# A change to a kernel

A Trainium2 kernel in Tile. Each change is traced through the code before it is run; then its result is given, and at the end why.

## The inputs

From the reference program:

~~~python
D_MODEL = 1024
BATCH = 1
SEQ = 2048
DEPTH = 1
CHUNK = 64
HEAD_DIM = 64
SGU_BLOCK = 128
A_GROUPS = 4
A_WIDTH = A_GROUPS * HEAD_DIM
B_HEADS = 6
B_WIDTH = B_HEADS * HEAD_DIM
DECAY_LORA = 64
AAA_LORA = 64
MV_LORA = 32
C_HEADS = 6
C_WIDTH = C_HEADS * HEAD_DIM
LEFT_CHUNKS = 8
BAND = (LEFT_CHUNKS + 1) * CHUNK
REL_CLIP = 256
MIX_WIDTH = A_WIDTH + B_WIDTH + C_WIDTH
A_COLS = 3 * A_WIDTH
B_SHIFT_COLS = 3 * B_WIDTH + DECAY_LORA + AAA_LORA
B_COLS = B_SHIFT_COLS + B_WIDTH
C_COLS = 4 * C_WIDTH
PROJ_COLS = A_COLS + B_COLS + C_COLS
DEEPNORM_ALPHA = (2 * DEPTH) ** 0.25
DEEPNORM_BETA = (8 * DEPTH) ** -0.25
LN_EPS = 1e-5
GN_EPS = 64e-5
kernel_name = 'hybrid_sgu_rwkv7_chunkattn_deepnorm'
_first_inputs = setup_inputs
_narrow_inputs = setup_inputs
~~~

The reference program's inputs, by name, type and shape:

~~~text
x: float32 [1, 2048, 1024]
c: float32 [1, 1024]
w_ada: float32 [1, 1024, 3072]
b_ada: float32 [1, 3072]
w_in: float32 [1, 1024, 3968]
sgu_ln_g: float32 [1, 256]
sgu_ln_b: float32 [1, 256]
w_spatial: float32 [1, 4, 128, 128]
b_spatial: float32 [1, 4, 128]
mu_shift: float32 [1, 1280]
w_decay0: float32 [1, 384]
w_decay2: float32 [1, 64, 384]
a0: float32 [1, 384]
a2: float32 [1, 64, 384]
k_k: float32 [1, 384]
k_a: float32 [1, 384]
r_k: float32 [1, 6, 64]
lnx_g: float32 [1, 384]
lnx_b: float32 [1, 384]
v0: float32 [0, 384]
v1: float32 [0, 384, 32]
v2: float32 [0, 32, 384]
rel_bias: float32 [1, 6, 513]
w_out: float32 [1, 1024, 1024]
ln_g: float32 [1, 1024]
ln_b: float32 [1, 1024]
~~~

## The kernel

This version passes the check below. Parts that the changes do not touch are left out, as marked.

~~~python
import math
from contextlib import ExitStack
import concourse.bass as bass
import concourse.tile as tile
from concourse import mybir
from concourse._compat import with_exitstack
F32 = mybir.dt.float32
F32R = mybir.dt.float32r
AF = mybir.ActivationFunctionType
ALU = mybir.AluOpType
AX = mybir.AxisListType
T = 2048
D = 1024
KT = 8
U = 512
NU = T // U
HALF = 2
C = 64
NOSYNC = mybir.DependencyInfo(mybir.DependencyClass.NoSync, mybir.DependencyReason.DATA)
NC8 = U // C
NKEY = 640
HPO = 2000
L1, L2, L3 = 1.2, 1.4, 1.6
LQ, LS, LT4, LT1 = 2.6, 1.4, 1.2, 1.0
EHALF = 0.6065306597126334 / 2
ALPHA = 2.0 ** 0.25
G_U, G_V, G_G = 0, 2, 4
G_R, G_K, G_VB, G_LO, G_GB = 6, 9, 12, 15, 16
G_Q, G_KC, G_VC, G_GC = 19, 22, 25, 28
P_C, P_BADA, P_MULO = 0, 8, 32
P_PAIR, N_PAIR = 33, 10
P_SGU = P_PAIR + 3 * N_PAIR
NPV = P_SGU + 4
K_ID, K_CENT, K_ONES, K_MASK, K_WM, K_B2, K_T0 = 0, 128, 256, 384, 512, 640, 642
NCST = 642
@with_exitstack
def kernel_body(
    ctx: ExitStack, tc: tile.TileContext,
    x: bass.AP, wada: bass.AP, win: bass.AP, wout: bass.AP, pv: bass.AP,
    cst: bass.AP, lora: bass.AP, wst: bass.AP, bsb: bass.AP, btab: bass.AP,
    lng: bass.AP, lnb: bass.AP, out: bass.AP,
):
    nc = tc.nc
    PE, V, A, G, SP = nc.tensor, nc.vector, nc.scalar, nc.gpsimd, nc.sync
    pool = ctx.enter_context(tc.tile_pool(name="sb", bufs=1))
    psum = ctx.enter_context(tc.tile_pool(name="ps", bufs=1, space=bass.MemoryType.PSUM))
    dram = ctx.enter_context(tc.tile_pool(name="dr", bufs=1, space=bass.MemoryType.DRAM))
    cnt = [0]
    def sb(shape, tag, bufs=1, dt=F32):
        cnt[0] += 1
        return pool.tile(shape, dt, tag=tag, bufs=bufs, name=f"{tag}_{cnt[0]}")
    def ps(tag, bufs, shape=(128, 512)):
        cnt[0] += 1
        return psum.tile(list(shape), F32, tag=tag, bufs=bufs, name=f"{tag}_{cnt[0]}")
    def pj():
        return ps("pj", 2)
    def at():
        return ps("at", 1)
    def rw():
        return ps("rw", 1)
    def rwp():
        return ps("rwp", 1)
    clk = [0.0]
    last_pe = [None]
    def in_order(ins, t):
        if last_pe[0] is not None:
            tc.add_manual_dep(ins, last_pe[0], NOSYNC, reason="order of the tensor engine")
        last_pe[0] = ins.name
        clk[0] += t
    def mm(o, l, r, start=True, stop=True):
        n = math.prod(r.shape[1:])
        i = PE.matmul(o, l, r, start=start, stop=stop)
        in_order(i.ins, n * (0.000417 if r.dtype == F32R else 0.00167))
    def tr(o, i, idn):
        x = PE.transpose(o, i, idn)
        in_order(x.ins, 0.00084 * i.shape[0])
    def after(t):
        return clk[0] + t
    pvt = sb([128, NPV], "pvt")
    SP.dma_start(pvt, pv)
    kc = sb([128, NCST], "kc")
    SP.dma_start(kc, cst[:, 0:NCST])
    ident = kc[:, K_ID:K_ID + 128]
    cent = kc[:, K_CENT:K_CENT + 128]
    ones_b = kc[:, K_ONES:K_ONES + 128]
# ... lines 86 to 88 left out
    thc = sb([128, 8], "thc")
    A.activation(thc, pvt[:, P_C:P_C + 8], AF.Tanh, scale=0.5)
    sc = sb([128, 8], "sc")
    V.scalar_tensor_tensor(sc, thc, 1.0, pvt[:, P_C:P_C + 8], ALU.add, ALU.mult)
    V.tensor_scalar(sc, sc, 0.5, None, ALU.mult)
    mod = sb([128, 24], "mod")
    ones1 = sb([128, 1], "ones1")
    G.memset(ones1, 1.0)
    def mod_acc(w):
        acc = sb([128, 128], "macc", bufs=2)
        V.tensor_scalar(acc, w[:, 0, :], sc[:, 0:1], None, ALU.mult)
        for k in range(1, KT):
            V.scalar_tensor_tensor(acc, w[:, k, :], sc[:, k:k + 1], acc, ALU.mult, ALU.add)
        return acc
    def mod_col(b, w, on_pe=False, acc=None):
        pm = pj()
        if on_pe:
            for k in range(KT):
                mm(pm[:, 0:1], w[:, k, :], sc[:, k:k + 1], k == 0, k == KT - 1)
        else:
            mm(pm[:, 0:1], acc or mod_acc(w), ones1)
        bias = pvt[:, P_BADA + b:P_BADA + b + 1]
        if b < 8:
            V.tensor_tensor(mod[:, b:b + 1], pm[:, 0:1], bias, ALU.add)
        else:
            V.scalar_tensor_tensor(mod[:, b:b + 1], pm[:, 0:1], 1.0, bias, ALU.add, ALU.add)
    slots = [("wl", 2), ("wl", 2), ("wh", 2), ("wh", 2), ("ns", 1), ("ar", 1), ("bk", 1), ("bt", 1),
             ("sv", 1), ("sav", 1), ("lr", 1), ("lr", 1), ("wl", 2), ("wl", 2), ("wh", 2), ("wh", 2)]
    xq0 = []
    def x_first(k0, n, tag, bufs):
        xq = sb([128, 4, 128 * n], tag, bufs=bufs)
        SP.dma_start(xq, x[0:U, k0 * 128:(k0 + n) * 128].rearrange("(i p) d -> p i d", p=128))
        for j in range(n):
            xq0.append(xq[:, :, j * 128:(j + 1) * 128])
    def h_tile(k, xk, h):
        pt = pj()
        for i in range(4):
            tr(pt[:, i * 128:(i + 1) * 128], xk[:, i, :], ident)
        hi = sb([128, U], f"hh{k}", dt=F32R)
        lo = sb([128, U], f"hl{k}", dt=F32R)
        h32 = sb([128, U], "h32", bufs=2)
        A.activation(h32, pt, AF.Identity, bias=mod[:, k:k + 1], scale=mod[:, 8 + k:9 + k])
        V.tensor_copy(hi, h32)
        V.tensor_tensor(lo, h32, hi.bitcast(F32), ALU.subtract)
        h[0].append(hi)
        h[1].append(lo)
    h0 = ([], [])
    for n in range(16):
        b = (n // 2) + 8 * (n % 2)
        tag, bufs = slots[n]
        if tag != "lr":
            w = sb([128, KT, 128], tag, bufs=bufs)
        elif n == 10:
            w2 = sb([128, 2, KT, 128], tag, bufs=bufs)
            w = w2[:, 0]
        else:
            w = w2[:, 1]
        SP.dma_start(w, wada[b])
        if n in (0, 4):
            x_first(n // 2, 2, "gb", 2)
        elif n in (7, 9, 11, 13):
            x_first((n + 1) // 2, 1, "gate" if n < 10 else "gateb", 2)
        mod_col(b, w, n % 3 == 2)
        if n % 2:
            h_tile(n // 2, xq0[n // 2], h0)
    omu = sb([128, 40], "omu")
    V.tensor_scalar(omu[:, 0:34], pvt[:, P_MULO:P_MULO + 34], -1.0, 1.0, ALU.mult, ALU.add)
    hp = sb([128, 3, 6], "hp")
    for p in range(3):
        b = P_PAIR + p * N_PAIR
        V.tensor_scalar(hp[:, p, 0:1], pvt[:, b + 3:b + 4], 0.5, None, ALU.mult)
        V.tensor_scalar(hp[:, p, 1:2], pvt[:, b + 4:b + 5], 0.5, None, ALU.mult)
        V.tensor_scalar(hp[:, p, 2:3], pvt[:, b + 5:b + 6], 0.5, None, ALU.mult)
        V.tensor_scalar(hp[:, p, 3:4], pvt[:, b + 5:b + 6], -1.0, None, ALU.mult)
        V.tensor_scalar(hp[:, p, 4:5], pvt[:, b + 6:b + 7], 0.5, None, ALU.mult)
        V.tensor_scalar(hp[:, p, 5:6], pvt[:, b + 6:b + 7], -0.5, 1.0, ALU.mult, ALU.add)
    lora_t = sb([128, 384], "lora")
    SP.dma_start(lora_t, lora)
    smask = sb([128, U], "smask")
    G.memset(smask, 1.0)
# ... lines 169 to 174 left out
    kcar = [dram.tile([128, U], F32, tag=f"kcar{p}", name=f"kcar{p}") for p in range(3)]
    vcar = [dram.tile([128, U], F32, tag=f"vcar{p}", name=f"vcar{p}") for p in range(3)]
    ydr = [[dram.tile([128, U], F32, tag=f"y{m}_{u}", name=f"y{m}_{u}") for u in range(NU)] for m in range(KT)]
    done = set()
    held = {}
    def room(tag, bufs):
        return held.get(tag, 0) < bufs
    def take(tag):
        held[tag] = held.get(tag, 0) + 1
    def free(*tags):
        for t in tags:
            held[t] -= 1
    def until(*keys):
        while not all(k in done for k in keys):
            yield None
    def next_h(u):
        h = ([], [])
        xq = []
        def step(k):
            if k % 2 == 0:
                xq[:] = [sb([128, 4, 256], "wr", bufs=2)]
                SP.dma_start(xq[0], x[u * U:(u + 1) * U, k * 128:(k + 2) * 128].rearrange("(i p) d -> p i d", p=128))
            h_tile(k, xq[0][:, :, (k % 2) * 128:(k % 2 + 1) * 128], h)
            if k == KT - 1:
                hcur[:] = [h]
        return step
    hcur = [h0]
    def split_w(src):
        wr = sb([128, KT, 128], "wr", bufs=2)
        SP.dma_start(wr, src)
        wl = sb([128, KT, 128], "wl", bufs=2, dt=F32R)
        wh = sb([128, KT, 128], "wh", bufs=2, dt=F32R)
        G.tensor_scalar(wh, wr, 1.0, 1.0, ALU.mult, ALU.mult)
        G.tensor_tensor(wl, wr, wh.bitcast(F32), ALU.subtract)
        return wh, wl
    def proj(g, evac, key, tag=None, bufs=1, then=None):
        while tag and not room(tag, bufs):
            yield None
        if tag:
            take(tag)
        hh, hl = hcur[0]
        wh, wl = split_w(win[g])
        pt = pj()
        for k in range(KT):
            mm(pt, wh[:, k, :], hh[k], k == 0, False)
            mm(pt, wh[:, k, :], hl[k], False, False)
            mm(pt, wl[:, k, :], hh[k], False, k == KT - 1)
            if then:
                then(k)
            if k < KT - 1:
                yield clk[0]
        got[key] = evac(pt)
        while accs:
            b, acc = accs.pop(0)
            mod_col(b, None, acc=acc)
        ready[key] = after(1.5)
        done.add(key)
        yield clk[0]
    got, ready = {}, {}
    def need(*keys):
        yield from until(*keys)
        yield max(ready[k] for k in keys)
    def mixer(slot, mucol, tag, bufs):
        def ev(pt):
            m = pvt[:, mucol:mucol + 1]
            o = sb([128, U], tag, bufs=bufs)
            A.activation(o, pt, AF.Copy, scale=omu[:, mucol - P_MULO:mucol - P_MULO + 1])
            V.scalar_tensor_tensor(o[:, 1:U], pt[:, 0:U - 1], m, o[:, 1:U], ALU.mult, ALU.add)
            V.scalar_tensor_tensor(o[:, 0:1], lastc[:, slot:slot + 1], m, o[:, 0:1], ALU.mult, ALU.add)
            V.tensor_copy(lastc[:, slot:slot + 1], pt[:, U - 1:U])
            return o
        return ev
    def gater(tag, bufs):
        def ev(pt):
            o = sb([128, U], tag, bufs=bufs)
            A.activation(o, pt, AF.Tanh, scale=0.5)
            V.scalar_tensor_tensor(o, o, 1.0, pt, ALU.add, ALU.mult)
            return o
        return ev
    def copier(tag, bufs, scale=1.0):
        def ev(pt):
            o = sb([128, U], tag, bufs=bufs)
            A.activation(o, pt, AF.Copy, scale=scale)
            return o
        return ev
    def spread(cols, pt, tag, bufs=1):
        big = sb([128, 4, 2, 64], tag, bufs=bufs)
        V.tensor_copy(big, cols.rearrange("p (i h) -> p i h", h=2).unsqueeze(3).to_broadcast([128, 4, 2, 64]))
        for i in range(4):
            tr(pt[:, i * 128:(i + 1) * 128], big[:, i].rearrange("p h d -> p (h d)"), ident)
        return pt
    def store_y(m, u, o):
        SP.dma_start(ydr[m][u], o)
        done.add(("y", m, u))
    HS = [slice(0, 64), slice(64, 128)]
    OS = [slice(64, 128), slice(0, 64)]
    c3 = lambda ap: ap.rearrange("p (c t) -> p c t", t=C)
    def rwkv_prep(p, u, before):
        yield after(1.5)
        yield from need(("lo", u), ("k", p, u), ("r", p, u), ("v", p, u))
        lo, k, r, v = (got[n] for n in (("lo", u), ("k", p, u), ("r", p, u), ("v", p, u)))
        b = P_PAIR + p * N_PAIR
        col = lambda i: pvt[:, b + i:b + i + 1]
# ... lines 278 to 282 left out
        A.activation(thz, pz, AF.Tanh, bias=hcol(0), scale=0.5)
# ... lines 284 to 287 left out
        A.activation(tha, pa, AF.Tanh, bias=hcol(1), scale=0.5)
        V.tensor_scalar(thz, thz, 1.0, None, ALU.add)
        ls = sb([128, U], "rc", bufs=2)
# ... lines 291 to 297 left out
        A.activation(e2, ls, AF.Exp, scale=EHALF)
        sq = sb([128, U], "rc", bufs=2)
        A.activation(sq, k, AF.Square, scale=col(5))
        yield after(3.5)
        pn = rwp()
        for i in range(4):
            mm(pn[:, 2 * i:2 * i + 2], sq[:, i * 128:(i + 1) * 128], bo2)
        rn = sb([128, 8], "rn", bufs=2)
# ... lines 306 to 308 left out
        prn = spread(rn, rwp(), "rd")
# ... lines 310 to 314 left out
        t2 = sb([128, U], "rc", bufs=2)
# ... lines 316 to 319 left out
        gb = sb([128, NC8, 2, C], "gb", bufs=2)
        for c0 in range(0, NC8, 4):
# ... lines 322 to 332 left out
        nd = dram.tile([4, NC8, 32, 32], F32, tag="nd", bufs=2, name=f"nd_{p}_{u}")
        td = dram.tile([32, 32, 32], F32, tag="td", bufs=2, name=f"td_{p}_{u}")
# ... lines 335 to 343 left out
        A.activation(kf, tha, AF.Identity, bias=hcol(5), scale=hcol(4))
# ... lines 345 to 347 left out
        rk = sb([128, U], "rc", bufs=2)
# ... lines 349 to 352 left out
        bon = sb([128, U], "bon", bufs=2)
# ... lines 354 to 360 left out
        p, u, gb, ns, ti, td = (s[n] for n in ("p", "u", "gb", "ns", "ti", "td"))
# ... lines 362 to 403 left out
    def rwkv_late(s):
        bk, ar, gb, v = s["bk"], s["ar"], s["gb"], s["v"]
        lr = sb([128, NC8, 2, 2, C], "lr")
        def lr_part(h, c0):
            A.copy(lr[HS[h], c0:c0 + 4, h], ar[HS[h], c0:c0 + 4])
        lr_part(0, 0)
        lr_part(1, 0)
        for c0 in range(0, NC8, 4):
# ... lines 412 to 424 left out
        for h in range(2):
            q = HS[h]
            yield after(1.6)
            lr_part(h, 4)
            pt = rwp()
            for c in range(NC8):
                tr(pt[:, c * C:(c + 1) * C], bk[q, c].rearrange("p s t -> p (s t)"), ident[q, q])
            if h == 0:
                A.copy(bt[:, 0].rearrange("p c t -> p (c t)"), pt)
            else:
                A.copy(bt[0:64, 1].rearrange("p c t -> p (c t)"), pt[64:128])
                A.copy(bt[64:128, 1].rearrange("p c t -> p (c t)"), pt[0:64])
        sv = sb([128, 2, NC8, C], "sv")
        sav = sb([128, 2, NC8, C], "sav")
        yield after(1.3)
        pv_ps = rwp()
        for i in range(4):
            mm(pv_ps[:, i * 128:(i + 1) * 128], v[:, i * 128:(i + 1) * 128], cent)
        pv4 = pv_ps.rearrange("p (i h d) -> p i h d", i=4, h=2)
        for h in range(2):
            o = OS[h]
            for e in range(2):
                A.copy(sv[o, h].rearrange("p (i e) d -> p i e d", e=2)[:, :, e, :], pv4[64 * e:64 * e + 64, :, h, :])
            G.tensor_copy(sav[o, h], sv[o, h])
        free("bv_in")
        s.update(lr=lr, bt=bt, sv=sv, sav=sav, late=after(1.5))
    def rwkv_chain(s):
        p, lr, bt, sv, sav, tt, pend = (s[n] for n in ("p", "lr", "bt", "sv", "sav", "tt", "pend"))
        gb = s["gb"]
        yield max(s["at"], s["late"])
        for h in range(2):
            V.tensor_copy(sv[HS[h], h, 0, :], state[p][HS[h]])
        yield after(1.0)
        py = rw()
        s["py"] = py
        for c in range(NC8):
            pr1 = ps("rc", 1)
            sp = sb([128, C], "sp", bufs=2)
            for h in range(2):
                q = HS[h]
                mm(pr1[q, 0:64], lr[:, c, h, 0, :], sv[:, h, c, :])
                A.activation(sp[q], sv[q, h, c, :], AF.Copy, scale=pend[q, c:c + 1])
            rhs = sb([128, C], "rhs", bufs=2)
            V.tensor_copy(rhs, pr1[:, 0:64])
            yield after(L1)
            for h in range(2):
                mm(pr1[HS[h], 64:128], tt[HS[h], c, :], rhs[HS[h]])
            for h in range(2):
                V.tensor_copy(sav[HS[h], h, c, :], pr1[HS[h], 64:128])
            yield after(L2)
            for h in range(2):
                mm(pr1[HS[h], 128:192], bt[:, h, c, :], sav[:, h, c, :])
            for h in range(2):
                q = HS[h]
                dst = sv[q, h, c + 1, :] if c + 1 < NC8 else state[p][q]
                V.scalar_tensor_tensor(dst, pr1[q, 128:192], pend[q, c:c + 1], sp[q], ALU.mult, ALU.add)
            for h in range(2):
                q = HS[h]
                mm(py[q, c * C:(c + 1) * C], sv[:, h, c, :], lr[:, c, h, 1, :], True, False)
                mm(py[q, c * C:(c + 1) * C], sav[q, h, c, :], gb[q, c, 1, :], False, True)
            yield after(L3)
    def rwkv_post(s):
        p, u, py, bon = (s[n] for n in ("p", "u", "py", "bon"))
        yield from need(("gb", p, u))
        gs = got["gb", p, u]
        b = P_PAIR + p * N_PAIR
        col = lambda i: pvt[:, b + i:b + i + 1]
        yg = sb([128, U], "pg")
        A.activation(yg, py, AF.Copy, scale=col(8))
        sq = sb([128, U], "pq")
        A.activation(sq, py, AF.Square)
        yield after(3.0)
        pn = rw()
        for i in range(4):
            mm(pn[:, 2 * i:2 * i + 2], sq[:, i * 128:(i + 1) * 128], bo2)
        rn = sb([128, 8], "rn2", bufs=2)
        rsq(rn, pn[:, 0:8], 1.0 / 64, 64e-5)
        yield after(5.0)
        prn = spread(rn, rw(), "pq")
        V.tensor_tensor(yg, yg, prn, ALU.mult)
        V.scalar_tensor_tensor(yg, yg, col(9), bon, ALU.add, ALU.add)
        V.scalar_tensor_tensor(gs, yg, 0.5, gs, ALU.mult, ALU.mult)
        store_y(2 + p, u, gs)
        free("gateb")
    half_m = sb([128, 8], "half_m")
    G.memset(half_m, -0.5)
    def rsq(o, src, mul, eps):
        V.tensor_scalar(o, src, mul, eps, ALU.mult, ALU.add)
        G.tensor_tensor(o, o, half_m[:, 0:o.shape[1]], ALU.pow)
    def attn_unit(p, u):
        keys = [(n, p, u) for n in ("ck", "cv", "cq", "cg")]
        bias = []
        for hh in range(2):
            bias.append(sb([128, NKEY], "bias", bufs=2))
            SP.dma_start(bias[hh], btab[2 * p + hh])
        yield from need(*keys)
        k, v, q, gs = (got[n] for n in keys)
        pt = at()
        for i in range(4):
            tr(pt[:, i * 128:(i + 1) * 128], v[:, i * 128:(i + 1) * 128], ident)
        vt = sb([128, 4, 128], "vt", bufs=3)
        A.copy(vt.rearrange("p i d -> p (i d)"), pt)
        kp = None
        if u > 0:
            kp = sb([128, U], "ck_in", bufs=3), sb([128, 4, 128], "vt", bufs=3)
            SP.dma_start(kp[0], kcar[p])
            SP.dma_start(kp[1].rearrange("p i d -> p (i d)"), vcar[p])
        if u < NU - 1:
            SP.dma_start(kcar[p], k)
            SP.dma_start(vcar[p], vt.rearrange("p i d -> p (i d)"))
        rs = sb([128, 8], "rs", bufs=2)
        def blocks(i):
            b = [(kp, j) for j in range(i, 4)] if u > 0 else []
            return b + [((k, vt), j) for j in range(0, i + 1)]
        def scores(i, h):
            bl = blocks(i)
            nb = len(bl)
            off = 128 * (5 - nb)
            qq = slice(64 * h, 64 * h + 64)
            s = ps("sc", 1, (128, NKEY))
            n = 0
            while n < nb:
                src, j = bl[n]
                m = 1
                while n + m < nb and bl[n + m][0][0] is src[0] and (n + m) < 4:
                    m += 1
                if n >= 4:
                    m = nb - n
                mm(s[:, n * 128:(n + m) * 128], q[qq, i * 128:(i + 1) * 128], src[0][qq, j * 128:(j + m) * 128])
                n += m
            pe = sb([128, NKEY], "pexp", bufs=2)
            nm = sb([128, 2], "nm", bufs=4)
            V.tensor_tensor_reduce(pe[:, 0:nb * 128], s[:, 0:nb * 128], bias[h][:, off:NKEY], -1.0, 3e38,
                                   ALU.add, ALU.min, nm[:, 0:1])
            A.activation(pe[:, 0:nb * 128], pe[:, 0:nb * 128], AF.Exp, bias=nm[:, 0:1], scale=-1.0,
                         accum_out=rs[:, 2 * i + h:2 * i + h + 1])
            return pe
        yield after(0.5)
        steps = [(i, h) for i in range(4) for h in range(2)]
        pe, t_pe = scores(0, 0), after(LQ)
        pts = []
        for n, (i, h) in enumerate(steps):
            bl = blocks(i)
            nb = len(bl)
            yield after(LS)
            if n < 7:
                nxt, t_nxt = scores(*steps[n + 1]), after(LQ)
            yield t_pe
            pT = sb([128, 5, 128], "pT", bufs=2)
            for n0 in range(0, nb, 4):
                m = min(4, nb - n0)
                if n0:
                    yield after(LT4)
                pt = at()
                for b in range(m):
                    tr(pt[:, b * 128:(b + 1) * 128], pe[:, (n0 + b) * 128:(n0 + b + 1) * 128], ident)
                dst = pT[:, n0:n0 + m, :].rearrange("p n q -> p (n q)")
                if m == 4:
                    A.copy(dst, pt[:, 0:m * 128])
                else:
                    V.tensor_copy(dst, pt[:, 0:m * 128])
            pts.append(pT)
            pe, t_pe = nxt, t_nxt
            if h == 0:
                continue
            yield after(LT1)
            po = at()
            for b in range(nb):
                src, j = bl[b]
                for hh in range(2):
                    mm(po[64 * hh:64 * hh + 64, 0:128], src[1][:, j, 64 * hh:64 * hh + 64], pts[hh][:, b, :], b == 0, b == nb - 1)
            pts = []
            gi = gs[:, i * 128:(i + 1) * 128]
            V.scalar_tensor_tensor(gi, po[:, 0:128], 0.5, gi, ALU.mult, ALU.mult)
        ri = sb([128, 8], "ri", bufs=2)
        V.reciprocal(ri, rs)
        yield after(1.5)
        pri = spread(ri, at(), "tmp", 2)
        V.tensor_tensor(gs, gs, pri, ALU.mult)
        store_y(5 + p, u, gs)
        free("ck_in", "cv_in", "cq_in", "gate")
    def sgu_unit(j, u):
        keys = [(n, j, u) for n in ("av", "au", "ag")]
        yield from need(*keys)
        v, uu_t, gs = (got[n] for n in keys)
        pt = at()
        for i in range(4):
            mm(pt[:, i * 128:(i + 1) * 128], v[:, i * 128:(i + 1) * 128], cent)
        sq = sb([128, U], "tmp", bufs=2)
        A.activation(sq, pt, AF.Square)
        rn = sb([128, 8], "rna", bufs=2)
        V.tensor_reduce(rn, sq.rearrange("p (n d) -> p n d", d=64), AX.X, ALU.add)
        rsq(rn, rn, 1.0 / 64, 1e-5)
        vn = sb([128, 4, 2, 64], "tmp", bufs=2)
        V.tensor_tensor(vn.rearrange("p i g d -> p (i g) d"), pt.rearrange("p (n d) -> p n d", d=64),
                        rn.unsqueeze(2).to_broadcast([128, 8, 64]), ALU.mult)
        yield after(7.0)
        pt = at()
        for i in range(4):
            for g in range(2):
                mm(pt[64 * g:64 * g + 64, i * 128:(i + 1) * 128], vn[:, i, g, :], wsm[:, 2 * j + g, :])
        s = sb([128, U], "tmp", bufs=2)
        V.scalar_tensor_tensor(s.rearrange("p (i t) -> p i t", i=4), pt.rearrange("p (i t) -> p i t", i=4),
                               pvt[:, P_SGU + j:P_SGU + j + 1],
                               bst[:, j, :].unsqueeze(1).to_broadcast([128, 4, 128]), ALU.mult, ALU.add)
        G.tensor_tensor(s, s, uu_t, ALU.mult)
# ... lines 631 to 649 left out
    def gate_cols(b0):
        for b in (b0, b0 + 1):
            w = sb([128, KT, 128], "wr", bufs=2)
            SP.dma_start(w, wada[b])
            acc = mod_acc(w)
            accs.append((b, acc))
# ... lines 656 to 660 left out
            def lo_ev(pt):
                lo = mixer(0, P_MULO, "lo", 2)(pt)
                A.activation(lo[0:64], lo[0:64], AF.Tanh)
                return lo
# ... lines 665 to 685 left out
    ORDER = [["B0", "C0", "B1", "C1", "A0", "B2", "C2", "A1"]] * 3 + [["B0", "C0", "B1", "C1", "B2", "A0", "C2", "A1"]]
    uorder = [(int(w[1]), u) for u in range(NU) for w in ORDER[u] if w[0] == "B"]
    def prepare():
        for n, (p, u) in enumerate(uorder):
            if n > 1:
                yield from until(("post",) + uorder[n - 2])
            yield from rwkv_prep(p, u, uorder[n - 1] if n else None)
            if n:
                yield from until(("chain",) + uorder[n - 1])
            yield from rwkv_late(unit[p, u])
            done.add(("late", p, u))
    def solves():
        for p, u in uorder:
            yield from until(("sent", p, u))
            yield from rwkv_solve(unit[p, u])
            done.add(("solved", p, u))
    def chains():
        for p, u in uorder:
            yield from until(("late", p, u), ("solved", p, u))
            yield from rwkv_chain(unit[p, u])
            done.add(("chain", p, u))
            yield from rwkv_post(unit[p, u])
            done.add(("post", p, u))
    def mixers():
        for u in range(NU):
            for w in ORDER[u]:
                if w[0] == "C":
                    yield from attn_unit(int(w[1]), u)
                elif w[0] == "A":
                    yield from sgu_unit(int(w[1]), u)
        done.add("mixed")
# ... lines 717 to 742 left out
    def split_out(n, k2, homes):
        wr = sb([128, 2, U], "wr", bufs=2)
        SP.dma_start(wr, wout[:, k2:k2 + 2, n * 512:(n + 1) * 512])
        for k in (k2, k2 + 1):
            hi, lw = homes[2 * k], homes[2 * k + 1]
            A.copy(hi, wr[:, k - k2, :])
            (V if k % 2 else G).tensor_tensor(lw, wr[:, k - k2, :], hi.bitcast(F32), ALU.subtract)
            wo[n, k] = hi, lw
    g1 = []
    def early_out():
        yield from until(("late",) + uorder[-1], ("solved",) + uorder[-1])
        g1.append(sb([128, D], "ns"))
        for n0 in range(2):
# ... lines 756 to 762 left out
        homes = []
        for tag, bufs in (("bk", 1), ("gb", 2)):
            t = sb([128, 2, U], tag, bufs=bufs, dt=F32R)
            homes += [t[:, 0], t[:, 1]]
        for tag, bufs in (("bk_in", 2), ("br_in", 2), ("bv_in", 2), ("rc", 2), ("ra", 1), ("rb", 1), ("rd", 1), ("e1", 1)):
            homes += [sb([128, U], tag, bufs=bufs, dt=F32R) for _ in range(bufs)]
        for k2 in range(0, KT, 2):
# ... lines 770 to 772 left out
    def outputs():
        yield from projections()
        homes = []
        for k in range(KT):
            homes += [sb([128, U], f"hh{k}", dt=F32R), sb([128, U], f"hl{k}", dt=F32R)]
        yield from until("wo1")
        for k2 in range(0, KT, 2):
            split_out(0, k2, homes)
        lng_t, lnb_t = [], []
        open_t = []
        def matmuls(t, order):
            u, i = t // 4, t % 4
            yield from until(*[("y", m, u) for m in range(KT)])
            yr = sb([128, KT, 128], "wr", bufs=2)
            for k in range(KT):
                SP.dma_start(yr[:, k, :], ydr[k][u][:, i * 128:(i + 1) * 128])
            yh = sb([128, KT, 128], "wh", bufs=2, dt=F32R)
            yl = sb([128, KT, 128], "wl", bufs=2, dt=F32R)
            V.tensor_copy(yh, yr)
            V.tensor_tensor(yl, yr, yh.bitcast(F32), ALU.subtract)
            if t < 2:
                xt = [sb([128, 512], "lo" if t else "h32", bufs=2) for _ in range(2)]
            else:
                xt = [sb([128, 512], tag, bufs=3) for tag in ("ck_in", "vt")]
            stt = sb([128, 2, 6], "bns", bufs=2)
            row = slice(t * 128, (t + 1) * 128)
            for n in range(2):
                SP.dma_start(xt[n], x[row, n * 512:(n + 1) * 512])
            open_t.append((row, xt, stt))
            yield clk[0]
            for n in order:
                cs = slice(n * 512, (n + 1) * 512)
                pt = pj()
                for k in range(KT):
                    woh, wol = wo[n, k]
                    mm(pt, yh[:, k, :], woh, k == 0, False)
                    mm(pt, yh[:, k, :], wol, False, False)
                    mm(pt, yl[:, k, :], woh, False, k == KT - 1)
                    yield clk[0]
                V.tensor_tensor(pt, pt, g1[0][:, cs], ALU.mult)
                V.scalar_tensor_tensor(xt[n], xt[n], ALPHA, pt, ALU.mult, ALU.add)
                V.bn_stats(stt[:, n, :], xt[n])
        def finish():
            row, xt, stt = open_t.pop(0)
            mv = sb([128, 2], "mv", bufs=2)
            V.bn_aggr(mv, stt.rearrange("p a b -> p (a b)"))
            rstd = sb([128, 2], "rstd", bufs=2)
            rsq(rstd[:, 0:1], mv[:, 1:2], 1.0, 1e-5)
            V.scalar_tensor_tensor(rstd[:, 1:2], mv[:, 0:1], -1.0, rstd[:, 0:1], ALU.mult, ALU.mult)
            for n in range(2):
                cs = slice(n * 512, (n + 1) * 512)
                A.activation(xt[n], xt[n], AF.Identity, bias=rstd[:, 1:2], scale=rstd[:, 0:1])
                V.tensor_tensor(xt[n], xt[n], lng_t[n], ALU.mult)
                G.tensor_tensor(xt[n], xt[n], lnb_t[0][:, cs], ALU.add)
                SP.dma_start(out[row, cs], xt[n])
        for t in range(T // 128):
            yield from matmuls(t, (1, 0))
            if t == 1:
                yield from until("mixed")
                lnb_t.append(sb([128, D], "ar"))
                SP.dma_start(lnb_t[0], lnb.partition_broadcast(128))
                for n in range(2):
                    lng_t.append(sb([128, 512], "cq_in", bufs=2))
                    SP.dma_start(lng_t[n], lng[n * 512:(n + 1) * 512].partition_broadcast(128))
                finish()
            if t:
                finish()
    drive([(chains(), 3 * HPO), (solves(), 2 * HPO), (prepare(), HPO), (mixers(), 0), (early_out(), 0), (outputs(), 0)])
def _layout(inp):
    import numpy as np
    f = lambda n: np.asarray(inp[n])
    x = f("x")[0]
    wada = np.ascontiguousarray(f("w_ada")[0].reshape(8, 128, 24, 128).transpose(2, 1, 0, 3))
    win = np.ascontiguousarray(f("w_in")[0].reshape(8, 128, 31, 128).transpose(2, 1, 0, 3))
    wout = np.ascontiguousarray(f("w_out")[0].reshape(8, 128, 1024).transpose(1, 0, 2))
    pv = np.zeros((128, NPV), np.float32)
    pv[:, P_C:P_C + 8] = f("c")[0].reshape(8, 128).T
    pv[:, P_BADA:P_BADA + 24] = f("b_ada")[0].reshape(24, 128).T
    mu = f("mu_shift")[0]
    pv[:, P_MULO] = mu[1152:1280]
    for p in range(3):
        s = slice(128 * p, 128 * p + 128)
        cols = [mu[0:384][s], mu[384:768][s], mu[768:1152][s]]
        cols += [f(n)[0].reshape(-1)[s] for n in ("w_decay0", "a0", "k_k", "k_a", "r_k", "lnx_g", "lnx_b")]
        for i, cc in enumerate(cols):
            pv[:, P_PAIR + p * N_PAIR + i] = cc
    for j in range(2):
        s = slice(128 * j, 128 * j + 128)
        pv[:, P_SGU + j] = f("sgu_ln_g")[0][s]
        pv[:, P_SGU + 2 + j] = f("sgu_ln_b")[0][s]
    cst = np.zeros((128, NCST + 256), np.float32)
    i = np.arange(128)
    same = (i[:, None] // 64) == (i[None, :] // 64)
    cst[:, K_ID:K_ID + 128] = np.eye(128)
    cst[:, K_CENT:K_CENT + 128] = np.eye(128) - same / 64.0
    cst[:, K_ONES:K_ONES + 128] = same
    sidx, tidx = i[:, None] % 64, np.arange(64)[None, :]
    cst[:, K_MASK:K_MASK + 64] = sidx < tidx
    cst[:, K_MASK + 64:K_MASK + 128] = sidx <= tidx
    cst[:, K_WM:K_WM + 128] = i[:, None] <= i[None, :]
    t0 = np.zeros((128, 8, 32), np.float32)
    for pp in range(128):
        for j in range(8):
            t0[pp, j, (pp // 32) * 8 + j] = 1.0
    cst[:, K_T0:K_T0 + 256] = t0.reshape(128, 256)
    cst[:64, K_B2] = 1.0
    cst[64:, K_B2 + 1] = 1.0
    lora = np.concatenate([f("w_decay2")[0], f("a2")[0]], axis=0)
    wst = np.ascontiguousarray(f("w_spatial")[0].transpose(2, 0, 1))
    bsb = np.ascontiguousarray(np.repeat(f("b_spatial")[0], 64, axis=0).reshape(2, 128, 128).transpose(1, 0, 2))
    qi, ki = np.arange(128)[:, None], np.arange(640)[None, :]
    idx = np.clip(qi + 512 - ki, -256, 256) + 256
    dead = ((qi < 64) & (ki >= 576)) | ((qi >= 64) & (ki < 64))
    btab = np.ascontiguousarray(np.where(dead[None], np.float32(-1e30), f("rel_bias")[0][:, idx]))
    return dict(x=x, wada=wada, win=win, wout=wout, pv=pv, cst=cst, lora=lora, wst=wst, bsb=bsb, btab=btab,
                lng=f("ln_g")[0], lnb=f("ln_b")[0])
_INS = ["x", "wada", "win", "wout", "pv", "cst", "lora", "wst", "bsb", "btab", "lng", "lnb"]
def kernel(**inputs):
    import numpy as _np
    import concourse.bacc as _bacc
    import concourse.tile as _tile
    from concourse.bass_utils import run_bass_kernel_spmd as _run
    nc = _bacc.Bacc("TRN2", target_bir_lowering=False, num_devices=1)
    laid = _layout(inputs)
    arrays, args = {}, []
    for name in _INS:
        a = _np.ascontiguousarray(laid[name])
        arrays[f"in_{name}_dram"] = a
        args.append(nc.dram_tensor(f"in_{name}_dram", a.shape, mybir.dt.from_np(a.dtype), kind="ExternalInput").ap())
    args.append(nc.dram_tensor("out_0_dram", (T, D), F32, kind="ExternalOutput").ap())
    with _tile.TileContext(nc, schedule_with_timeline_sim=True) as tc:
        kernel_body(tc, *args)
    r = _run(nc, [arrays], core_ids=[0])
    return r.results[0]["out_0_dram"].reshape(1, T, D)
~~~

## The check

Each version is built for the chip and then run in the instruction-level simulator with its race detector on. The run must end, and the outputs must be finite and agree with the reference within bounds. A version can fail by a data race, a semaphore race, a deadlock, NaN or inf, wrong values, a read of memory that it has not written, or a refusal by the build. The simulator fills memory that was never written with NaN and refuses most reads of bytes that still belong to an earlier tile. Tile gives a tile its slot at its first write; tiles of one tag take their slots in the order in which the code first writes them, while other ready work may be reordered; a deadlock over slots is found when the kernel is built. The race detector takes semaphore waits and drains, with what follows from them, as order. Queue order serves between TensorE's matmuls and transposes, except in the row-tile case below; on another engine it does not order a compute instruction's write after an earlier compute instruction's read, whatever the distance. It also counts as data races, when nothing orders them, two engines on one PSUM bank and 32-partition quadrant, reads included; two matmuls from different row tiles of one tiling mode into one bank and quadrant; and two Pool instructions in which different Q7 cores both read or both write the same 16 partitions, the cores being counted from each operand's start partition. A wait on an engine's compute instruction covers its earlier compute instructions. Most reads of SBUF or PSUM bytes last written under another tensor's name are refused, padding included.

## Change 1, to the kernel above

~~~diff
--- before.py
+++ after.py
@@ -36,7 +36,7 @@
 @with_exitstack
 def kernel_body(
     ctx: ExitStack, tc: tile.TileContext,
-    x: bass.AP, wada: bass.AP, win: bass.AP, wout: bass.AP, pv: bass.AP,
+    x: bass.AP, xt: bass.AP, wada: bass.AP, win: bass.AP, wout: bass.AP, pv: bass.AP,
     cst: bass.AP, lora: bass.AP, wst: bass.AP, bsb: bass.AP, btab: bass.AP,
     lng: bass.AP, lnb: bass.AP, out: bass.AP,
 ):
@@ -56,8 +56,6 @@
         return ps("pj", 2)
     def at():
         return ps("at", 1)
-    def rw():
-        return ps("rw", 1)
     def rwp():
         return ps("rwp", 1)
     clk = [0.0]
@@ -114,20 +112,12 @@
             V.scalar_tensor_tensor(mod[:, b:b + 1], pm[:, 0:1], 1.0, bias, ALU.add, ALU.add)
     slots = [("wl", 2), ("wl", 2), ("wh", 2), ("wh", 2), ("ns", 1), ("ar", 1), ("bk", 1), ("bt", 1),
              ("sv", 1), ("sav", 1), ("lr", 1), ("lr", 1), ("wl", 2), ("wl", 2), ("wh", 2), ("wh", 2)]
-    xq0 = []
-    def x_first(k0, n, tag, bufs):
-        xq = sb([128, 4, 128 * n], tag, bufs=bufs)
-        SP.dma_start(xq, x[0:U, k0 * 128:(k0 + n) * 128].rearrange("(i p) d -> p i d", p=128))
-        for j in range(n):
-            xq0.append(xq[:, :, j * 128:(j + 1) * 128])
-    def h_tile(k, xk, h):
-        pt = pj()
-        for i in range(4):
-            tr(pt[:, i * 128:(i + 1) * 128], xk[:, i, :], ident)
+    def h_tile(k, u, h):
+        h32 = sb([128, U], "h32", bufs=2)
+        SP.dma_start(h32, xt[k * 128:(k + 1) * 128, u * U:(u + 1) * U])
         hi = sb([128, U], f"hh{k}", dt=F32R)
         lo = sb([128, U], f"hl{k}", dt=F32R)
-        h32 = sb([128, U], "h32", bufs=2)
-        A.activation(h32, pt, AF.Identity, bias=mod[:, k:k + 1], scale=mod[:, 8 + k:9 + k])
+        A.activation(h32, h32, AF.Identity, bias=mod[:, k:k + 1], scale=mod[:, 8 + k:9 + k])
         V.tensor_copy(hi, h32)
         V.tensor_tensor(lo, h32, hi.bitcast(F32), ALU.subtract)
         h[0].append(hi)
@@ -144,13 +134,9 @@
         else:
             w = w2[:, 1]
         SP.dma_start(w, wada[b])
-        if n in (0, 4):
-            x_first(n // 2, 2, "gb", 2)
-        elif n in (7, 9, 11, 13):
-            x_first((n + 1) // 2, 1, "gate" if n < 10 else "gateb", 2)
         mod_col(b, w, n % 3 == 2)
         if n % 2:
-            h_tile(n // 2, xq0[n // 2], h0)
+            h_tile(n // 2, 0, h0)
     omu = sb([128, 40], "omu")
     V.tensor_scalar(omu[:, 0:34], pvt[:, P_MULO:P_MULO + 34], -1.0, 1.0, ALU.mult, ALU.add)
     hp = sb([128, 3, 6], "hp")
@@ -189,12 +175,8 @@
             yield None
     def next_h(u):
         h = ([], [])
-        xq = []
         def step(k):
-            if k % 2 == 0:
-                xq[:] = [sb([128, 4, 256], "wr", bufs=2)]
-                SP.dma_start(xq[0], x[u * U:(u + 1) * U, k * 128:(k + 2) * 128].rearrange("(i p) d -> p i d", p=128))
-            h_tile(k, xq[0][:, :, (k % 2) * 128:(k % 2 + 1) * 128], h)
+            h_tile(k, u, h)
             if k == KT - 1:
                 hcur[:] = [h]
         return step
@@ -455,10 +437,26 @@
         for h in range(2):
             V.tensor_copy(sv[HS[h], h, 0, :], state[p][HS[h]])
         yield after(1.0)
-        py = rw()
-        s["py"] = py
+        b = P_PAIR + p * N_PAIR
+        yg = sb([128, U], "pg")
+        sq = sb([128, U], "pq")
+        def outputs(c, pr1):
+            for h in range(2):
+                q = HS[h]
+                o = pr1[q, 256 + (c % 4) * C:256 + (c % 4 + 1) * C]
+                mm(o, sv[:, h, c, :], lr[:, c, h, 1, :], True, False)
+                mm(o, sav[q, h, c, :], gb[q, c, 1, :], False, True)
+            if c % 4 == 3:
+                cs = slice((c - 3) * C, (c + 1) * C)
+                A.activation(yg[:, cs], pr1[:, 256:512], AF.Copy, scale=pvt[:, b + 8:b + 9])
+                A.activation(sq[:, cs], pr1[:, 256:512], AF.Square)
         for c in range(NC8):
-            pr1 = ps("rc", 1)
+            if c:
+                outputs(c - 1, pr1)
+                if c % 4 == 0:
+                    yield after(L3)
+            if c % 4 == 0:
+                pr1 = ps("rc", 1)
             sp = sb([128, C], "sp", bufs=2)
             for h in range(2):
                 q = HS[h]
@@ -478,29 +476,23 @@
                 q = HS[h]
                 dst = sv[q, h, c + 1, :] if c + 1 < NC8 else state[p][q]
                 V.scalar_tensor_tensor(dst, pr1[q, 128:192], pend[q, c:c + 1], sp[q], ALU.mult, ALU.add)
-            for h in range(2):
-                q = HS[h]
-                mm(py[q, c * C:(c + 1) * C], sv[:, h, c, :], lr[:, c, h, 1, :], True, False)
-                mm(py[q, c * C:(c + 1) * C], sav[q, h, c, :], gb[q, c, 1, :], False, True)
             yield after(L3)
+        outputs(NC8 - 1, pr1)
+        s.update(yg=yg, sq=sq)
     def rwkv_post(s):
-        p, u, py, bon = (s[n] for n in ("p", "u", "py", "bon"))
+        p, u, yg, sq, bon = (s[n] for n in ("p", "u", "yg", "sq", "bon"))
         yield from need(("gb", p, u))
         gs = got["gb", p, u]
         b = P_PAIR + p * N_PAIR
         col = lambda i: pvt[:, b + i:b + i + 1]
-        yg = sb([128, U], "pg")
-        A.activation(yg, py, AF.Copy, scale=col(8))
-        sq = sb([128, U], "pq")
-        A.activation(sq, py, AF.Square)
         yield after(3.0)
-        pn = rw()
+        pn = rwp()
         for i in range(4):
             mm(pn[:, 2 * i:2 * i + 2], sq[:, i * 128:(i + 1) * 128], bo2)
         rn = sb([128, 8], "rn2", bufs=2)
         rsq(rn, pn[:, 0:8], 1.0 / 64, 64e-5)
         yield after(5.0)
-        prn = spread(rn, rw(), "pq")
+        prn = spread(rn, rwp(), "pq")
         V.tensor_tensor(yg, yg, prn, ALU.mult)
         V.scalar_tensor_tensor(yg, yg, col(9), bon, ALU.add, ALU.add)
         V.scalar_tensor_tensor(gs, yg, 0.5, gs, ALU.mult, ALU.mult)
@@ -536,64 +528,79 @@
         def blocks(i):
             b = [(kp, j) for j in range(i, 4)] if u > 0 else []
             return b + [((k, vt), j) for j in range(0, i + 1)]
-        def scores(i, h):
+        def scores(i):
             bl = blocks(i)
             nb = len(bl)
+            s = ps("sc", 1, (128, 1536))
+            seg = ([], [])
+            for h in range(2):
+                base = 0 if not h else 1536 - nb * 128
+                cuts = [4] if not h else [nb - 4]
+                n = 0
+                while n < nb:
+                    m = 1
+                    while n + m < nb and bl[n + m][0][0] is bl[n][0][0] and n + m not in cuts:
+                        m += 1
+                    seg[h].append((h, base + n * 128, n, m))
+                    n += m
+            a0, a1 = seg
+            if nb == 5:
+                order = [a0[0], a1[0]] + a0[1:-1] + a1[1:-1] + [a0[-1], a1[-1]]
+            else:
+                order = [z for pair in zip(a0, a1) for z in pair]
+            for h, c0, n, m in order:
+                qq = slice(64 * h, 64 * h + 64)
+                src, j = bl[n]
+                mm(s[:, c0:c0 + m * 128], q[qq, i * 128:(i + 1) * 128], src[0][qq, j * 128:(j + m) * 128])
+            return s
+        def softmax(i, h, s):
+            nb = len(blocks(i))
             off = 128 * (5 - nb)
-            qq = slice(64 * h, 64 * h + 64)
-            s = ps("sc", 1, (128, NKEY))
-            n = 0
-            while n < nb:
-                src, j = bl[n]
-                m = 1
-                while n + m < nb and bl[n + m][0][0] is src[0] and (n + m) < 4:
-                    m += 1
-                if n >= 4:
-                    m = nb - n
-                mm(s[:, n * 128:(n + m) * 128], q[qq, i * 128:(i + 1) * 128], src[0][qq, j * 128:(j + m) * 128])
-                n += m
+            c0 = 0 if not h else 1536 - nb * 128
             pe = sb([128, NKEY], "pexp", bufs=2)
             nm = sb([128, 2], "nm", bufs=4)
-            V.tensor_tensor_reduce(pe[:, 0:nb * 128], s[:, 0:nb * 128], bias[h][:, off:NKEY], -1.0, 3e38,
+            V.tensor_tensor_reduce(pe[:, 0:nb * 128], s[:, c0:c0 + nb * 128], bias[h][:, off:NKEY], -1.0, 3e38,
                                    ALU.add, ALU.min, nm[:, 0:1])
             A.activation(pe[:, 0:nb * 128], pe[:, 0:nb * 128], AF.Exp, bias=nm[:, 0:1], scale=-1.0,
                          accum_out=rs[:, 2 * i + h:2 * i + h + 1])
             return pe
         yield after(0.5)
-        steps = [(i, h) for i in range(4) for h in range(2)]
-        pe, t_pe = scores(0, 0), after(LQ)
-        pts = []
-        for n, (i, h) in enumerate(steps):
+        s = scores(0)
+        pe = [softmax(0, h, s) for h in range(2)]
+        t_pe = after(LQ)
+        for i in range(4):
             bl = blocks(i)
             nb = len(bl)
-            yield after(LS)
-            if n < 7:
-                nxt, t_nxt = scores(*steps[n + 1]), after(LQ)
             yield t_pe
-            pT = sb([128, 5, 128], "pT", bufs=2)
-            for n0 in range(0, nb, 4):
-                m = min(4, nb - n0)
-                if n0:
+            if i < 3:
+                s = scores(i + 1)
+            pT = sb([128, 2, 5, 128], "pT")
+            nxt = []
+            for h in range(2):
+                pt = at()
+                m = min(4, nb)
+                for b in range(m):
+                    tr(pt[:, b * 128:(b + 1) * 128], pe[h][:, b * 128:(b + 1) * 128], ident)
+                A.copy(pT[:, h, 0:m, :].rearrange("p n q -> p (n q)"), pt[:, 0:m * 128])
+                if h == 0 or nb < 5:
                     yield after(LT4)
+                if h == 0 and i < 3 and nb < 5:
+                    nxt.append(softmax(i + 1, 0, s))
+            if nb == 5:
+                yield after(LT4)
                 pt = at()
-                for b in range(m):
-                    tr(pt[:, b * 128:(b + 1) * 128], pe[:, (n0 + b) * 128:(n0 + b + 1) * 128], ident)
-                dst = pT[:, n0:n0 + m, :].rearrange("p n q -> p (n q)")
-                if m == 4:
-                    A.copy(dst, pt[:, 0:m * 128])
-                else:
-                    V.tensor_copy(dst, pt[:, 0:m * 128])
-            pts.append(pT)
-            pe, t_pe = nxt, t_nxt
-            if h == 0:
-                continue
+                for h in range(2):
+                    tr(pt[:, h * 128:(h + 1) * 128], pe[h][:, 512:640], ident)
+                V.tensor_copy(pT[:, :, 4, :], pt[:, 0:256].rearrange("p (h q) -> p h q", h=2))
+            if i < 3:
+                nxt += [softmax(i + 1, h, s) for h in range(len(nxt), 2)]
+                pe, t_pe = nxt, after(LQ)
             yield after(LT1)
             po = at()
             for b in range(nb):
                 src, j = bl[b]
-                for hh in range(2):
-                    mm(po[64 * hh:64 * hh + 64, 0:128], src[1][:, j, 64 * hh:64 * hh + 64], pts[hh][:, b, :], b == 0, b == nb - 1)
-            pts = []
+                for h in range(2):
+                    mm(po[64 * h:64 * h + 64, 0:128], src[1][:, j, 64 * h:64 * h + 64], pT[:, h, b, :], b == 0, b == nb - 1)
             gi = gs[:, i * 128:(i + 1) * 128]
             V.scalar_tensor_tensor(gi, po[:, 0:128], 0.5, gi, ALU.mult, ALU.mult)
         ri = sb([128, 8], "ri", bufs=2)
@@ -791,14 +798,14 @@
             V.tensor_copy(yh, yr)
             V.tensor_tensor(yl, yr, yh.bitcast(F32), ALU.subtract)
             if t < 2:
-                xt = [sb([128, 512], "lo" if t else "h32", bufs=2) for _ in range(2)]
+                xr = [sb([128, 512], "lo" if t else "h32", bufs=2) for _ in range(2)]
             else:
-                xt = [sb([128, 512], tag, bufs=3) for tag in ("ck_in", "vt")]
+                xr = [sb([128, 512], tag, bufs=3) for tag in ("ck_in", "vt")]
             stt = sb([128, 2, 6], "bns", bufs=2)
             row = slice(t * 128, (t + 1) * 128)
             for n in range(2):
-                SP.dma_start(xt[n], x[row, n * 512:(n + 1) * 512])
-            open_t.append((row, xt, stt))
+                SP.dma_start(xr[n], x[row, n * 512:(n + 1) * 512])
+            open_t.append((row, xr, stt))
             yield clk[0]
             for n in order:
                 cs = slice(n * 512, (n + 1) * 512)
@@ -810,10 +817,10 @@
                     mm(pt, yl[:, k, :], woh, False, k == KT - 1)
                     yield clk[0]
                 V.tensor_tensor(pt, pt, g1[0][:, cs], ALU.mult)
-                V.scalar_tensor_tensor(xt[n], xt[n], ALPHA, pt, ALU.mult, ALU.add)
-                V.bn_stats(stt[:, n, :], xt[n])
+                V.scalar_tensor_tensor(xr[n], xr[n], ALPHA, pt, ALU.mult, ALU.add)
+                V.bn_stats(stt[:, n, :], xr[n])
         def finish():
-            row, xt, stt = open_t.pop(0)
+            row, xr, stt = open_t.pop(0)
             mv = sb([128, 2], "mv", bufs=2)
             V.bn_aggr(mv, stt.rearrange("p a b -> p (a b)"))
             rstd = sb([128, 2], "rstd", bufs=2)
@@ -821,10 +828,10 @@
             V.scalar_tensor_tensor(rstd[:, 1:2], mv[:, 0:1], -1.0, rstd[:, 0:1], ALU.mult, ALU.mult)
             for n in range(2):
                 cs = slice(n * 512, (n + 1) * 512)
-                A.activation(xt[n], xt[n], AF.Identity, bias=rstd[:, 1:2], scale=rstd[:, 0:1])
-                V.tensor_tensor(xt[n], xt[n], lng_t[n], ALU.mult)
-                G.tensor_tensor(xt[n], xt[n], lnb_t[0][:, cs], ALU.add)
-                SP.dma_start(out[row, cs], xt[n])
+                A.activation(xr[n], xr[n], AF.Identity, bias=rstd[:, 1:2], scale=rstd[:, 0:1])
+                V.tensor_tensor(xr[n], xr[n], lng_t[n], ALU.mult)
+                G.tensor_tensor(xr[n], xr[n], lnb_t[0][:, cs], ALU.add)
+                SP.dma_start(out[row, cs], xr[n])
         for t in range(T // 128):
             yield from matmuls(t, (1, 0))
             if t == 1:
@@ -884,9 +891,9 @@
     idx = np.clip(qi + 512 - ki, -256, 256) + 256
     dead = ((qi < 64) & (ki >= 576)) | ((qi >= 64) & (ki < 64))
     btab = np.ascontiguousarray(np.where(dead[None], np.float32(-1e30), f("rel_bias")[0][:, idx]))
-    return dict(x=x, wada=wada, win=win, wout=wout, pv=pv, cst=cst, lora=lora, wst=wst, bsb=bsb, btab=btab,
+    return dict(x=x, xt=np.ascontiguousarray(x.T), wada=wada, win=win, wout=wout, pv=pv, cst=cst, lora=lora, wst=wst, bsb=bsb, btab=btab,
                 lng=f("ln_g")[0], lnb=f("ln_b")[0])
-_INS = ["x", "wada", "win", "wout", "pv", "cst", "lora", "wst", "bsb", "btab", "lng", "lnb"]
+_INS = ["x", "xt", "wada", "win", "wout", "pv", "cst", "lora", "wst", "bsb", "btab", "lng", "lnb"]
 def kernel(**inputs):
     import numpy as _np
     import concourse.bacc as _bacc
~~~

### Trace

1. The hunks, in order.
- Signature, `_layout`, `_INS`: new DRAM input `xt` = `x.T`, shape [1024, 2048].
- `rw()` removed: PSUM tag `rw` (one bank) goes.
- `x_first` removed; `h_tile` DMAs `xt` into `h32` (bufs 2) and activates in place, without a `pj` tile or transposes.
- Start-up loop and `next_h`: pass `u`; the `gb`, `gate`, `gateb`, `wr` staging loads go.
- `rwkv_chain`: outputs move into columns 256:512 of `pr1` (tag `rc`, now one tile per four chunks); `yg` (`pg`) and `sq` (`pq`) are filled here.
- `rwkv_post`: `pn` and `prn` move to tag `rwp`.
- `attn_unit`: `s` becomes [128, 1536] and holds both heads; `softmax` is split off; `pT` becomes [128, 2, 5, 128], bufs 1.
- `matmuls`, `finish`: local `xt` renamed `xr`.

2. Does PSUM still fit? Before: `pj` 2, `at` 1, `rw` 1, `rwp` 1, `rc` 1, `sc` 2 (640 fp32 = 2560 B) = 8 banks. After: `pj` 2, `at` 1, `rwp` 1, `rc` 1, `sc` 3 (6144 B) = 8 banks. In SBUF, `pT` is 5120 B in one buffer against 2 × 2560 B before. The printed tags fit.

3. `h_tile`. For k=0, u=0 the DMA reads `xt[0:128, 0:512]`; for k=7, u=3 it reads `xt[896:1024, 1536:2048]`, in bounds. Feature index on partitions, tokens on the free axis, as the transposes gave. The DMA writes all of `h32` before `A.activation(h32, h32, ...)` reads it. Its bias and scale `mod[:, k]`, `mod[:, 8+k]` are written at n=2k and n=2k+1, before the call at odd n. The removed transposes carried only waits for their own `xq` and `pt`. Tile k+2 of `h32` needs the release of tile k, whose readers write `hh{k}`, `hl{k}` after matmuls already issued when `then(k)` runs. No cycle arises there.

4. `rwkv_chain`, by hand. c=0: new `pr1`; columns 0:64, 64:128, 128:192 are written and read. c=1: `outputs(0, pr1)` writes 256:320. c=4: `outputs(3, pr1)` writes 448:512, then ScalarE reads `pr1[:, 256:512]` into `yg[:, 0:256]` and `sq[:, 0:256]`; only then is the next `pr1` taken. After the loop `outputs(7, pr1)` fills 256:512 of `yg` and `sq`. All 256 columns on both partition halves are written before the read.

5. Do the shared-bank `start` flags spoil a sum? The Trainium skill, "PSUM — Partial Sum Buffer", states that a first matmul clears the written-bits of the bank on its quadrants and leaves the data. The only two-matmul group is `mm(o, sv..., True, False)` followed directly by `mm(o, sav..., False, True)`, with no yield between and `in_order` chaining them. The h=1 group writes quadrants 2 and 3 only. Finished columns keep their values.

6. Row tiles in `pr1`. `sav[q, ...]` and `tt[HS[h], ...]` start at partition 64h and write `pr1[q, ...]`: row tile 0 reaches quadrants 0 and 1, row tile 64 reaches quadrants 2 and 3. They never meet in a quadrant. ScalarE, VectorE and TensorE accesses of the one tile are serialised per bank by Tile.

7. `rwp` shared between `prepare` and `chains`. In `rwkv_post`, `pn` is read by `rsq`'s `V.tensor_scalar` before `yield after(5.0)`, and `prn` is read by `V.tensor_tensor(yg, yg, prn, ...)` with no yield. In the printed part of `rwkv_late`, `pt` and `pv_ps` are copied out before the next yield. Tag `pq`: `big` follows the four matmuls that read `sq`. The reader of `prn` in `rwkv_prep`, and any remaining use of `rw` in `rwkv_solve` or `early_out`, are left out.

8. `scores`, u=0. nb = i+1. Head 0 writes 0:nb·128, bank 0. Head 1 writes 1536−nb·128:1536, that is 1408:1536 at i=0 and 1024:1536 at i=3, bank 2. One segment per head; `zip` issues both. The two heads use different banks.

9. `scores`, u≥1, where nb=5 for every i. Head 1 has base 896 and a cut at 1; head 0 has a cut at 4.
- i=0: a0 = 0:512, 512:640; a1 = 896:1024, 1024:1408, 1408:1536. Order: 0:512 (h0), 896:1024 (h1), 1024:1408 (h1), 512:640 (h0), 1408:1536 (h1).
- i=1: a0 = 0:384, 384:512, 512:640; a1 = 896:1024, 1024:1280, 1280:1536.
- i=3: a0 = 0:128, 128:512, 512:640; a1 = 896:1024, 1024:1536.
No matmul crosses a bank edge, and every column that `softmax` reads (0:640, 896:1536) is written. Bank 1 (columns 512:1024) receives `a1[0]` and `a0[-1]` on every trip.

10. Are those two writes from different row tiles, and does anything order them? The line is `mm(s[:, c0:c0 + m * 128], q[qq, ...], src[0][qq, ...])` with `qq = slice(64 * h, 64 * h + 64)`. The Trainium skill, "TensorE: Matmul & The Clock Gate", states that the row of the tile position comes from the operands' start partition, and that matmuls in distinct row groups run concurrently. So `a1[0]` is row tile 64 and `a0[-1]` is row tile 0, both with K=64 and M=128, one tiling mode, both writing all four quadrants. Between them stand only further score matmuls. `in_order` adds a `NOSYNC` edge, which is queue order, and Tile gives two TensorE writes within one tile queue order only. The waits of `a0[-1]` are on `q`, `k` and the readers of the previous `s`; none of these follows `a1[0]`. The check does not accept queue order across row tiles, and disjoint columns do not help, since the unit is bank and quadrant. Before the change each head had its own `s` tile, and the second head's matmuls waited for `tensor_tensor_reduce` to release the slot; that wait between the heads is gone. The pair is unordered from unit (p=0, u=1), i=0 onward.

11. Slots in the new attention loop. `pexp` has 2 slots, both held by `pe`. With nb<5, `softmax(i+1, 0, s)` needs the slot of `pe[0]`, whose transposes are already issued. With nb=5 both new tiles come after `tr(..., pe[h][:, 512:640], ...)`. `scores(i+1)` follows both reads of the old `s`. `po` reads `pT[:, h, b, :]` for b<nb: blocks 0:m come from `A.copy`, block 4 from `V.tensor_copy`. The `po` groups sit in separate quadrant pairs. Slots and first reads are in order.

12. The rename to `xr` is consistent in `matmuls` and `finish`; the inner `outputs` is local to `rwkv_chain`.

13. Weighing. Steps 2 to 8, 11 and 12 close on printed lines, apart from the omitted part noted in step 7. Step 10 holds on every schedule once u=1 is reached: two matmuls of different row tiles write bank 1 of `s` with no semaphore between them. The u=0 work before it shows no fault. The forecast is that the build succeeds and the race detector reports this PSUM bank conflict as a data race.

Verdict before the run: it fails with a data race (chance of passing: 17 in 100).

### Result

The version failed with a data race.

~~~text
PsumBankConflict: PSUM bank conflict (core 0): PE WRITE(sc_694_3841) and the earlier PE WRITE(sc_694_3841) both use PSUM bank 5, partitions 0-31, and nothing orders them: the earlier instruction is PE instruction #1798 and engine PE is only synchronized with PE instructions through #1768. PSUM collision: two Tensor Engine matmuls from different row tiles (stationary operands at SBUF partitions 64 and 0, tiling mode 64x128) write the same PSUM bank quadrant (partitions 0-127 and 0-127) without ordering. The PE array runs different row tiles of one tiling mode concurrently; on trn2 this is NRT error 1004 (PSUM_COLLISION) at 4 or more fp32 columns per matmul and silently wrong sums at 1-2 columns.
Prior Instruction I-3843 :  PE Matmult out=[dt.float32@sc_694_3841_set+896:[[1536, 128], [1, 128]]] in=[dt.float32@ck_in_691_3829_set+32768:[[512, 64], [1, 128]], dt.float32@cq_in_671_3696_set+32768:[[512, 64], [1, 128]]] start_tensor_calc=True stop_tensor_calc=True tile_size=(64, 128) tile_position=(64, 0) 
Current Instruction I-3845 :  PE Matmult out=[dt.float32@sc_694_3841_set+512:[[1536, 128], [1, 128]]] in=[dt.float32@ck_in_642_3522_set:[[512, 64], [1, 128]], dt.float32@cq_in_671_3696_set:[[512, 64], [1, 128]]] start_tensor_calc=True stop_tensor_calc=True tile_size=(64, 128) tile_position=(0, 0) 
~~~

## Trying a fix

Step 10 found this fault. In `sc_694_3841`, I-3843 (offset 896, stationary at partition 64) is `a1[0]` and I-3845 (offset 512, partition 0) is `a0[-1]`; PE #1798 lies past the covered #1768. A repair must put another engine's wait between these two bank-1 writes.

~~~diff
--- before.py
+++ after.py
@@ -546,5 +546,5 @@
             a0, a1 = seg
             if nb == 5:
-                order = [a0[0], a1[0]] + a0[1:-1] + a1[1:-1] + [a0[-1], a1[-1]]
+                order = [a0[-1], a1[-1]] + a0[1:-1] + a1[1:-1] + [a0[0], a1[0]]
             else:
                 order = [z for pair in zip(a0, a1) for z in pair]
@@ -552,4 +552,6 @@
                 qq = slice(64 * h, 64 * h + 64)
                 src, j = bl[n]
+                if c0 == 896:
+                    V.tensor_copy(s[:, 896:897], s[:, 512:513])
                 mm(s[:, c0:c0 + m * 128], q[qq, i * 128:(i + 1) * 128], src[0][qq, j * 128:(j + m) * 128])
             return s
~~~

The copy reads column 512, so it waits for `a0[-1]`; `a1[0]` overwrites column 896, so it waits for the copy. That orders the row tiles by semaphores. Scores stay the same, since every segment is a single matmul and clearing bits leaves data. No slot or bank is added, and only nb=5 reaches column 896. The remaining risk is a later fault that this first one hid, in u≥1 or in left-out lines. Chance of passing: 85 in 100.

The patched version passed the check.

The run confirms that the patch closes the conflict on the simulator; the patched version was not run on a chip. The patch cures the fault: the copy reads what `a0[-1]` wrote and writes a column that `a1[0]` overwrites, so TensorE waits on VectorE between the two row tiles. It gives up the overlap of those two matmuls and keeps both heads in one `s`. The fix section says that a repair must put another engine's wait between the writes; that is too strict, since keeping the two heads' columns in different banks would also remove the conflict. The reordering and the copy were not tested apart.

## Why change 1 failed

The deciding rule comes from the Trainium skill, "PSUM — Partial Sum Buffer": matmuls of different row tiles of one tiling mode need synchronisation to write one bank and quadrant, even at disjoint columns. Before the change each head took its own `s` in a single slot, and its matmuls waited for the earlier `tensor_tensor_reduce`.

The hazard is real on trn2: the same page reports error 1004 at four or more fp32 columns per matmul, and these write 128. Whether the one matmul in between hides the overlap on a chip was not run.

The trace in hindsight. Step 10 decided it, on the column ranges of step 9. The message does not name the unit; (p=0, u=1) is likely.

One false phrase, without effect: step 3 says the transposes "carried only waits for their own `xq` and `pt`"; they also read `ident`, a view of `kc`.

Step 7 rested on left-out lines of `rwkv_prep`, `rwkv_solve` and `early_out`. The patched version keeps the shared `rwp` and the new `pr1` layout, which closes steps 4 to 7 for the simulator. The trace named no second fault.

To carry over. When matmuls whose operands start at different partitions (two 64-row heads) are moved into one PSUM tile, list each output's columns by 512-column bank. Any bank and quadrant written from two row tiles of one tiling mode needs an order between the writes that comes from semaphore waits or a drain, since queue order and disjoint columns do not order them.
